# Rescheduling the convolution pipeline across the projection steps, with its intermediate moved to PSUM and most of the bias-table work moved to the second block

A Trainium2 kernel in Tile, reviewed for correctness before it was run.

## The reference

~~~python
import math
import jax, jax.numpy as jnp
from jax import lax
import numpy as np
D_MODEL = 1024
BATCH = 1
SEQ = 2048
DEPTH = 1
GRID_W = 64
CTX_LEN = 256
MIX_DIM = D_MODEL
ATT_DIM = MIX_DIM // 2
CONV_DIM = MIX_DIM - ATT_DIM
HEAD_DIM = 64
N_HEADS = ATT_DIM // HEAD_DIM
NA_ROWS = 8
NA_COLS = 16
CONV_WIDTH = 31
D_FF = 4 * D_MODEL
IN_PROJ_DIM = 3 * ATT_DIM + 2 * CONV_DIM
N_MOD = 6
ROPE_BASE = 10000.0
EPS = 1e-6
kernel_name = 'hymba_na_conformer_dit_block'
def rms_norm(x, g):
    xf = x.astype(jnp.float32)
    y = xf * lax.rsqrt(jnp.mean(xf * xf, axis=-1, keepdims=True) + EPS)
    return (y * g.astype(jnp.float32)).astype(x.dtype)
def modulate(h, shift, scale):
    return h * (1 + scale) + shift
def split_heads(t):
    b, l, _ = t.shape
    return t.reshape(b, l, N_HEADS, HEAD_DIM)
def split_proj(p):
    q = split_heads(p[..., :ATT_DIM])
    k = split_heads(p[..., ATT_DIM:2 * ATT_DIM])
    v = split_heads(p[..., 2 * ATT_DIM:3 * ATT_DIM])
    u = p[..., 3 * ATT_DIM:]
    return q, k, v, u
def rope_half(xh, pos):
    n_pairs = xh.shape[-1] // 2
    inv_freq = ROPE_BASE ** (-jnp.arange(n_pairs, dtype=jnp.float32) / n_pairs)
    ang = pos.astype(jnp.float32)[:, None] * inv_freq[None, :]
    cos = jnp.cos(ang)[None, :, None, :]
    sin = jnp.sin(ang)[None, :, None, :]
    x1 = xh[..., :n_pairs].astype(jnp.float32)
    x2 = xh[..., n_pairs:].astype(jnp.float32)
    return jnp.concatenate([x1 * cos - x2 * sin, x2 * cos + x1 * sin], axis=-1).astype(xh.dtype)
def axial_rope(x, row_pos, col_pos):
    half = HEAD_DIM // 2
    return jnp.concatenate([rope_half(x[..., :half], row_pos),
                            rope_half(x[..., half:], col_pos)], axis=-1)
def conformer_conv(u, kernel, bias, ln_g, ln_b):
    a, b = jnp.split(u, 2, axis=-1)
    h = a * jax.nn.sigmoid(b)
    pad = CONV_WIDTH // 2
    h = lax.conv_general_dilated(h, kernel[:, None, :].astype(h.dtype), window_strides=(1,),
                                 padding=[(pad, pad)], dimension_numbers=('NWC', 'WIO', 'NWC'),
                                 feature_group_count=CONV_DIM) + bias
    hf = h.astype(jnp.float32)
    mu = jnp.mean(hf, axis=-1, keepdims=True)
    var = jnp.mean(jnp.square(hf - mu), axis=-1, keepdims=True)
    hn = (hf - mu) * lax.rsqrt(var + EPS) * ln_g + ln_b
    return jax.nn.silu(hn).astype(u.dtype)
def sq_relu_mlp(h, w1, w2):
    return jnp.square(jax.nn.relu(h @ w1)) @ w2
def context_attention(q, k, v):
    b, lc = q.shape[0], q.shape[1]
    s = jnp.einsum('bqhd,bkhd->bhqk', q, k).astype(jnp.float32) * HEAD_DIM ** -0.5
    p = jax.nn.softmax(s, axis=-1).astype(v.dtype)
    o = jnp.einsum('bhqk,bkhd->bqhd', p, v)
    return o.reshape(b, lc, ATT_DIM)
def neighbourhood_attention(q_rot, q, k_rot, v, k_ctx, v_ctx, rpb):
    b, l, h, dh = q.shape
    rows = l // GRID_W
    kr = min(NA_ROWS, rows)
    scale = dh ** -0.5
    q_rot_g = q_rot.reshape(b, rows, GRID_W, h, dh).transpose(1, 0, 2, 3, 4)
    q_g = q.reshape(b, rows, GRID_W, h, dh).transpose(1, 0, 2, 3, 4)
    k_g = k_rot.reshape(b, rows, GRID_W, h, dh)
    v_g = v.reshape(b, rows, GRID_W, h, dh)
    row_start = np.clip(np.arange(rows) - kr // 2, 0, rows - kr).astype(np.int32)
    col_start = np.clip(np.arange(GRID_W) - NA_COLS // 2, 0, GRID_W - NA_COLS)
    col_idx = (col_start[:, None] + np.arange(NA_COLS)[None, :]).astype(np.int32)
    col_off = (col_idx - np.arange(GRID_W)[:, None] + (NA_COLS - 1)).astype(np.int32)
    rpb_cols = rpb[:, :, col_off]
    def one_row(args):
        qr_rot, qr, r, rs = args
        k_rows = lax.dynamic_slice_in_dim(k_g, rs, kr, axis=1)
        v_rows = lax.dynamic_slice_in_dim(v_g, rs, kr, axis=1)
        kw = k_rows[:, :, col_idx]
        vw = v_rows[:, :, col_idx]
        row_off = rs + jnp.arange(kr) - r + (NA_ROWS - 1)
        bias = rpb_cols[:, row_off].transpose(0, 2, 1, 3)
        s_win = jnp.einsum('bqhd,biqjhd->bhqij', qr_rot, kw).astype(jnp.float32) * scale
        s_win = (s_win + bias.astype(jnp.float32)[None]).reshape(b, h, GRID_W, kr * NA_COLS)
        s_ctx = jnp.einsum('bqhd,bchd->bhqc', qr, k_ctx).astype(jnp.float32) * scale
        p = jax.nn.softmax(jnp.concatenate([s_win, s_ctx], axis=-1), axis=-1).astype(v.dtype)
        p_win = p[..., :kr * NA_COLS].reshape(b, h, GRID_W, kr, NA_COLS)
        p_ctx = p[..., kr * NA_COLS:]
        return (jnp.einsum('bhqij,biqjhd->bqhd', p_win, vw)
                + jnp.einsum('bhqc,bchd->bqhd', p_ctx, v_ctx))
    out = lax.map(one_row, (q_rot_g, q_g, jnp.arange(rows, dtype=jnp.int32), jnp.asarray(row_start)))
    return out.transpose(1, 0, 2, 3, 4).reshape(b, l, h * dh)
def setup_inputs(seed: int = 0) -> dict:
    key = jax.random.key(seed)
    ks = jax.random.split(key, 18)
    n = jax.random.normal
    return {
        'x': n(ks[0], (BATCH, SEQ, D_MODEL), jnp.float32),
        'c': n(ks[1], (BATCH, D_MODEL), jnp.float32),
        'ctx': n(ks[2], (BATCH, CTX_LEN, D_MODEL), jnp.float32),
        'c_ctx': n(ks[3], (D_MODEL,), jnp.float32),
        'w_ada': n(ks[4], (DEPTH, D_MODEL, N_MOD * D_MODEL), jnp.float32) * (0.5 * D_MODEL ** -0.5),
        'b_ada': 0.02 * n(ks[5], (DEPTH, N_MOD * D_MODEL), jnp.float32),
        'norm1_g': 1.0 + 0.02 * n(ks[6], (DEPTH, D_MODEL), jnp.float32),
        'norm2_g': 1.0 + 0.02 * n(ks[7], (DEPTH, D_MODEL), jnp.float32),
        'w_in': n(ks[8], (DEPTH, D_MODEL, IN_PROJ_DIM), jnp.float32) * D_MODEL ** -0.5,
        'dw_kernel': n(ks[9], (DEPTH, CONV_WIDTH, CONV_DIM), jnp.float32) * CONV_WIDTH ** -0.5,
        'dw_bias': 0.02 * n(ks[10], (DEPTH, CONV_DIM), jnp.float32),
        'conv_ln_g': 1.0 + 0.02 * n(ks[11], (DEPTH, CONV_DIM), jnp.float32),
        'conv_ln_b': 0.02 * n(ks[12], (DEPTH, CONV_DIM), jnp.float32),
        'rpb': 0.5 * n(ks[13], (DEPTH, N_HEADS, 2 * NA_ROWS - 1, 2 * NA_COLS - 1), jnp.float32),
        'w_out': n(ks[14], (DEPTH, MIX_DIM, D_MODEL), jnp.float32) * MIX_DIM ** -0.5,
        'w_mlp1': n(ks[15], (DEPTH, D_MODEL, D_FF), jnp.float32) * D_MODEL ** -0.5,
        'w_mlp2': n(ks[16], (DEPTH, D_FF, D_MODEL), jnp.float32) * D_FF ** -0.5,
        'final_g': 1.0 + 0.02 * n(ks[17], (D_MODEL,), jnp.float32),
    }
def reference(x, c, ctx, c_ctx, w_ada, b_ada, norm1_g, norm2_g, w_in, dw_kernel, dw_bias,
              conv_ln_g, conv_ln_b, rpb, w_out, w_mlp1, w_mlp2, final_g):
    l = x.shape[1]
    t = jnp.arange(l, dtype=jnp.int32)
    row_pos = t // GRID_W
    col_pos = t % GRID_W
    silu_c = jax.nn.silu(c)
    silu_cc = jax.nn.silu(c_ctx)[None]
    for i in range(DEPTH):
        last = i == DEPTH - 1
        mod_x = (silu_c @ w_ada[i] + b_ada[i])[:, None, :]
        mod_c = (silu_cc @ w_ada[i] + b_ada[i])[:, None, :]
        sh1, sc1, g1, sh2, sc2, g2 = jnp.split(mod_x, N_MOD, axis=-1)
        csh1, csc1, cg1, csh2, csc2, cg2 = jnp.split(mod_c, N_MOD, axis=-1)
        hx = modulate(rms_norm(x, norm1_g[i]), sh1, sc1)
        hc = modulate(rms_norm(ctx, norm1_g[i]), csh1, csc1)
        qx, kx, vx, ux = split_proj(hx @ w_in[i])
        if last:
            kvc = hc @ w_in[i][:, ATT_DIM:3 * ATT_DIM]
            kc, vc = split_heads(kvc[..., :ATT_DIM]), split_heads(kvc[..., ATT_DIM:])
        else:
            qc, kc, vc, uc = split_proj(hc @ w_in[i])
        qx_rot = axial_rope(qx, row_pos, col_pos)
        kx_rot = axial_rope(kx, row_pos, col_pos)
        attn_x = neighbourhood_attention(qx_rot, qx, kx_rot, vx, kc, vc, rpb[i])
        conv_x = conformer_conv(ux, dw_kernel[i], dw_bias[i], conv_ln_g[i], conv_ln_b[i])
        x_new = x + g1 * (jnp.concatenate([attn_x, conv_x], axis=-1) @ w_out[i])
        hx2 = modulate(rms_norm(x_new, norm2_g[i]), sh2, sc2)
        x_new = x_new + g2 * sq_relu_mlp(hx2, w_mlp1[i], w_mlp2[i])
        if not last:
            attn_c = context_attention(qc, kc, vc)
            conv_c = conformer_conv(uc, dw_kernel[i], dw_bias[i], conv_ln_g[i], conv_ln_b[i])
            ctx = ctx + cg1 * (jnp.concatenate([attn_c, conv_c], axis=-1) @ w_out[i])
            hc2 = modulate(rms_norm(ctx, norm2_g[i]), csh2, csc2)
            ctx = ctx + cg2 * sq_relu_mlp(hc2, w_mlp1[i], w_mlp2[i])
        x = x_new
    return rms_norm(x, final_g)
_drawn_inputs = setup_inputs
def setup_inputs(seed=0):
    import zlib
    import numpy as np
    out = dict(_drawn_inputs(seed))
    spreads = {}
    factors = {'ctx': 3.104,
     'norm1_g': 8.0,
     'norm2_g': 15.718,
     'dw_bias': 24.769,
     'conv_ln_g': 36.202,
     'conv_ln_b': 39.105,
     'rpb': 7.564,
     'final_g': 22.438}
    for name, (base, spread) in spreads.items():
        noise = np.random.default_rng([zlib.crc32(name.encode()), seed]).standard_normal(out[name].shape)
        drawn = base * np.exp(spread * noise) if base else spread * noise
        out[name] = __import__('jax').numpy.asarray(drawn.astype(out[name].dtype))
    for name, factor in factors.items():
        out[name] = (out[name] * factor).astype(out[name].dtype)
    return out
~~~

## The kernel before

This version passed the check below.

Parts that the change does not touch are left out, as marked.

~~~python
from collections import deque
from contextlib import ExitStack
import numpy as np
import concourse.bass as bass
import concourse.tile as tile
from concourse import mybir
from concourse.masks import make_identity
from concourse._compat import with_exitstack
F32 = mybir.dt.float32
F32R = mybir.dt.float32r
BF16 = mybir.dt.bfloat16
AF = mybir.ActivationFunctionType
ALU = mybir.AluOpType
PSUM = bass.MemoryType.PSUM
DRAM = bass.MemoryType.DRAM
P = 128
D = 1024
S = 2048
CTX = 256
ROWS, W = 32, 64
HD = 64
FF = 4096
CW = 31
PAD = CW // 2
NKR, NKC = 8, 16
NEG = -1e30
EPS = 1e-6
KD = D // P
TB = 4
BLK = 1024
NB = S // BLK
CL = P - CW + 1
NCB = -(-S // CL)
HR = CL * (NCB - 1) + P
@with_exitstack
def hybrid_layer(ctx: ExitStack, tc: tile.TileContext, a: dict, out: bass.AP):
    nc = tc.nc
    TE, VE, SE, GE, SY = nc.tensor, nc.vector, nc.scalar, nc.gpsimd, nc.sync
    const = ctx.enter_context(tc.tile_pool(name="const", bufs=1))
    ring = ctx.enter_context(tc.tile_pool(name="ring", bufs=1))
    ps = ctx.enter_context(tc.tile_pool(name="ps", bufs=1, space=PSUM))
    dr = ctx.enter_context(tc.tile_pool(name="dr", bufs=1, space=DRAM))
    pall = ps.tile([P, 4096], F32, name="pall")
    free_ps = deque(range(4))
    def psA(name, hold=None):
        i = free_ps.popleft()
        (free_ps if hold is None else hold).append(i)
        return pall[:, i * 1024:(i + 1) * 1024]
    def raw(name, dt=F32):
        return ring.tile([P, 1024], dt, tag="R", bufs=4, name=name)
    def wtile(name):
        return ring.tile([P, 1024], F32R, tag="W", bufs=8, name=name)
    n_t = [0]
    def ttile(name, pool=None):
# ... lines 55 to 57 left out
        return pool.tile([P, 4096], F32R, tag="T", bufs=2, name=name)
    def gtile(shape, dt, name):
        return ring.tile(shape, dt, tag="G", bufs=4, name=name)
    def f(t):
        return t.bitcast(F32)
    def split_w(src_ap, kdim, name, eng=None):
        r = raw(name + "r")
        rv = r.rearrange("p (k n) -> p k n", k=kdim)
# ... lines 66 to 75 left out
    q_d = dr.tile([4, 2, 2, P, S], F32, name="q_d")
    k_d = dr.tile([4, P, S + CTX], F32, name="k_d")
    VW = ROWS * 40
    v_d = dr.tile([2 * VW + CTX, 2 * 512], F32, name="v_d")
    at_d = dr.tile([4, 2, P, S], F32, name="at_d")
    cv_d = dr.tile([4, P, S], F32, name="cv_d")
    h_d = dr.tile([HR, 512], F32, name="h_d")
    xn_d = dr.tile([S, D], F32, name="xn_d")
    xm_d = dr.tile([S - TB * P, D], F32, name="xm_d")
    xc_d = dr.tile([CTX, D], F32, name="xc_d")
    g_d = dr.tile([3, D], F32, name="g_d")
    rp_d = dr.tile([120, 96], F32, name="rp_d")
    ZL = 120 * 96 + 96
    z_d = dr.tile([32 * ZL + 16384], F32, name="z_d")
    tf_d = dr.tile([8, 2, 32, 15 * 40], F32, name="tf_d")
    ti_d = dr.tile([8, 2, 32, 14 * 40], F32, name="ti_d")
    bias_d = [dr.tile([16, 4, 32, n], F32, name=f"bias_d{i}") for i, n in enumerate((320, 440, 320))]
    ident = const.tile([P, P], F32, name="ident")
    ones = const.tile([P, P], F32, name="ones")
    epst = const.tile([P, 1], F32, name="epst")
    vcol = const.tile([P, 8], F32, name="vcol")
    sil = const.tile([P, 16], F32, name="sil")
    rst = const.tile([P, 16], F32, name="rst")
    tbp = ExitStack()
    tb_ = tbp.enter_context(tc.tile_pool(name="tb", bufs=1))
    ip = ExitStack()
    pa = ip.enter_context(tc.tile_pool(name="pa", bufs=1))
# ... lines 103 to 115 left out
    def x_tile(name):
        return pa.tile([P, D], F32, tag="x", bufs=4, name=name)
# ... lines 118 to 134 left out
    gb = pa.tile([P, D], F32, tag="H", bufs=3, name="gb")
# ... lines 136 to 147 left out
    pm = [psA("pmS", pm_held), psA("pmC", pm_held)]
    pk = psA("pdwk")
    TE.transpose(pk[:, 128:144], crow, ident[:16, :16])
    SE.activation(sil, pk[:, 128:144], AF.Silu)
    silb = sil.rearrange("p (j k) -> p k j", j=2).unsqueeze(3).broadcast_to([P, KD, 2, 64])
    silh = pa.tile([P, KD, P], F32R, tag="cos", name="silh")
    sill = pa.tile([P, KD, P], F32R, tag="sin", name="sill")
# ... lines 155 to 157 left out
    for hf in (1, 0):
        for n in range(2):
            TE.matmul(pm[hf][:, n * 512:(n + 1) * 512], ones[0:1, :], brow[hf][:, n * 512:(n + 1) * 512],
                      start=True, stop=False)
    def ada_step(hf, k):
        src = wts[hf, k // 4][:, k % 4, :]
        wh, wl = wtile(f"wah{k}{hf}"), wtile(f"wal{k}{hf}")
        SE.copy(wh, src)
        (GE if k % 3 == 1 else VE).tensor_tensor(wl, src, f(wh), ALU.subtract)
        for n in range(2):
            sl = slice(n * 512, (n + 1) * 512)
# ... lines 169 to 172 left out
    def norm_mod(tiles, A, B, name, sq=None):
        n = len(tiles)
        ss = pa.tile([P, 4], F32, tag="ss", bufs=2, name=name + "ss")
        for i, xt in enumerate(tiles):
            jk = gtile([P, D], BF16, f"{name}j{i}")
            SE.activation(jk, xt, AF.Square, accum_out=ss[:, i:i + 1])
        rstd_of(ss[:, 0:n], ss[:, 0:n])
        def scale(i):
            VE.scalar_tensor_tensor(tiles[i], tiles[i], ss[:, i:i + 1], A, ALU.mult, ALU.mult)
        def shift(i, eng=GE):
            eng.tensor_tensor(tiles[i], tiles[i], B, ALU.add)
        return scale, shift
    def trans(xt, dh, dl, name):
        pt = psA(name)
        for k in range(KD):
            TE.transpose(pt[:, k * P:(k + 1) * P], xt[:, k * P:(k + 1) * P], ident)
# ... lines 189 to 194 left out
    Ar = pa.tile([P, D], F32, name="Ar")
    Br = pa.tile([P, D], F32, name="Br")
    Ac = pa.tile([P, D], F32, tag="acc", bufs=2, name="Ac")
    Bc = pa.tile([P, D], F32, tag="acc", bufs=2, name="Bc")
    T0 = new_T("t00")
    ss0 = pa.tile([P, 4], F32, tag="ss", bufs=2, name="ss0")
# ... lines 201 to 221 left out
    def bias_start():
# ... lines 223 to 226 left out
        bt_["cm"] = pa.tile([64, 40], F32, name="cm")
        SY.dma_start(bt_["cm"], a["colmask"])
        SY.dma_start(z_d[0:32 * ZL].rearrange("(c l) -> c l", c=32)[:, 0:120 * 96],
                     rp_d.rearrange("a b -> (a b)").partition_broadcast(32))
    def bias_head(q):
        tb = gtile([64, 15, 40], F32, f"tb{q}")
        for hf in range(2):
# ... lines 234 to 253 left out
    class Mix:
        def __init__(self, u, big, sq):
            self.u, self.big, self.sq = u, big, sq
        def load(self):
            self.load_c()
            self.load_a()
# ... lines 260 to 263 left out
        def load_a(self):
# ... lines 265 to 267 left out
            for j, t in ((0, self.ar), (1, self.sq)):
                for h in range(2):
                    SY.dma_start(t[h * 64:h * 64 + 64].rearrange("p (k n) -> p k n", k=4),
                                 at_d[:, h, j * 64:j * 64 + 64, sl].rearrange("k p n -> p k n"))
            (GE if u else VE).tensor_tensor(self.ar, self.ar, self.sq, ALU.add)
        def split(self):
            u = self.u
            ah, ch = (gtile([P, 1024], F32R, f"m{i}h{u}") for i in "ac")
            al, cl = (raw(f"m{i}l{u}", F32R) for i in "ac")
            SE.copy(ah, self.ar)
            (GE if u else VE).tensor_tensor(al, self.ar, f(ah), ALU.subtract)
            VE.tensor_copy(ch, self.cx)
            VE.tensor_tensor(cl, self.cx, f(ch), ALU.subtract)
            self.hl = [(ah, al), (ch, cl)]
        def get(self, k, t):
            h, l = self.hl[k // 4]
            o = (k % 4) * 256 + t * P
            return h[:, o:o + P], l[:, o:o + P]
    w_in = a["w_in"][0]
    def load_win(segs, name):
        ws = []
        for hf in range(2):
# ... lines 290 to 297 left out
            ws.append(split_w(src, 4, f"{name}_{hf}"))
        def get(k, sl):
            h, l = ws[k // 4]
            kk = k % 4
            return (h.rearrange("p (k n) -> p k n", k=4)[:, kk, sl],
                    l.rearrange("p (k n) -> p k n", k=4)[:, kk, sl])
        return get
    bg, bgp, pe_todo, pe_later = deque(), deque(), [], []
    credit = {}
    BGP = -1000
    def pump(nv, npool):
        for i, (q, n) in enumerate(((bg, nv), (bgp, npool))):
            credit[i] = credit.get(i, 0) + n
            while q and credit[i] > 0:
                cost, fn = q.popleft()
                credit[i] -= cost
                with tc.high_priority(offset=BGP):
                    fn()
            if not q:
                credit[i] = min(credit[i], 0)
    cvc = {}
    def conv_loads():
        br = pa.tile([P, 512], F32, name="cbias")
        SY.dma_start(br, a["dw_bias"][0].partition_broadcast(P))
        dwr = gtile([CW, 512], F32, "dwr")
        SY.dma_start(dwr, a["dw_kernel"][0])
        raw_ = gtile([P, 2, 512], F32, "dftr")
        SY.dma_start(raw_[:, 0, 0:P + 2 * CL], a["dft"])
        SY.dma_start(raw_[0:CW, 1, 0:2 * P], a["dft_k"])
        z = gtile([P, 512], F32, "hz")
        VE.memset(z, 0.0)
        SY.dma_start(h_d[0:PAD], z[0:PAD])
        SY.dma_start(h_d[PAD + S:HR], z[0:HR - PAD - S])
        cvc.update(br=br, dwr=dwr, raw=raw_)
    def conv_tables():
        ab = pa.tile([P, 2, 512], F32, name="cab")
        dwr, raw_ = cvc.pop("dwr"), cvc.pop("raw")
        pt = psA("pab")
        for z in range(2):
            TE.matmul(pt[:, z * 512:(z + 1) * 512], raw_[0:CW, 1, z * P:(z + 1) * P], dwr, start=True, stop=True)
        VE.tensor_copy(ab, pt.rearrange("p (z n) -> p z n", z=2))
        hl = pa.tile([P, 2, P + 2 * CL], F32R, name="chl")
        r = raw_[:, 0, 0:P + 2 * CL]
        SE.copy(hl[:, 0, :], r)
        VE.tensor_tensor(hl[:, 1, :], r, f(hl)[:, 0, :], ALU.subtract)
        held = []
        cvc.update(ab=ab, hl=hl, held=held, ps=psA("pcv", held))
    class Conv:
        def __init__(self, i):
            self.i, self.t0 = i, i * CL
            self.n = min(CL, S - self.t0)
        def load(self):
            self.w = pa.tile([P, 2, 512], F32R, tag="H", bufs=3, name=f"cw{self.i}")
            SY.dma_start(f(self.w)[:, 0, :], h_d[self.t0:self.t0 + P])
        def split(self):
            SE.copy(self.w[:, 1, :], f(self.w)[:, 0, :])
            VE.tensor_tensor(self.w[:, 0, :], f(self.w)[:, 0, :], f(self.w)[:, 1, :], ALU.subtract)
        def fwd(self):
            i, hl, o = self.i, cvc["hl"], cvc["ps"][:, 0:512]
            mm3(o, hl[:, 0, 0:P], hl[:, 1, 0:P], self.w[:, 1, :], self.w[:, 0, :], True, True)
            y = pa.tile([P, 2, 512], F32, tag="acc", bufs=2, name=f"cy{i}")
            VE.tensor_tensor(y, o.unsqueeze(1).broadcast_to([P, 2, 512]), cvc["ab"], ALU.mult)
            self.yh = pa.tile([P, 2, 512], F32R, tag="H", bufs=3, name=f"cyh{i}")
            self.yl = pa.tile([P, 2, 512], F32R, tag="H", bufs=3, name=f"cyl{i}")
            SE.copy(self.yh, y)
            VE.tensor_tensor(self.yl, y, f(self.yh), ALU.subtract)
        def inv(self):
            i, hl, o = self.i, cvc["hl"], cvc["ps"][0:CL, 512:1024]
            for z in range(2):
                sl = slice(P + z * CL, P + (z + 1) * CL)
                mm3(o, hl[:, 0, sl], hl[:, 1, sl], self.yh[:, z, :], self.yl[:, z, :], z == 0, z == 1)
            self.o = pa.tile([CL, 512], F32, tag="acc", bufs=2, name=f"co{i}")
            st = pa.tile([CL, 10], F32, tag="cst", bufs=2, name=f"cst{i}")
            VE.tensor_tensor(self.o, o, cvc["br"][0:CL], ALU.add)
            VE.bn_stats(st[:, 0:6], self.o)
            VE.bn_aggr(st[:, 6:8], st[:, 0:6])
            rstd_of(st[:, 8:9], st[:, 7:8], 1)
            VE.tensor_scalar(self.o, self.o, st[:, 6:7], st[:, 8:9], ALU.subtract, ALU.mult)
        def turn(self):
            i, o = self.i, cvc["ps"]
            cx = pa.tile([P, 4, CL], F32, tag="ccx", bufs=1, name=f"ccx{i}")
            for k in range(4):
                TE.transpose(o[:, k * CL:(k + 1) * CL], self.o[:, k * P:(k + 1) * P], ident[:CL, :CL])
            for k in range(4):
                SE.activation(cx[:, k, :], o[:, k * CL:(k + 1) * CL], AF.Silu, bias=lnb[:, k:k + 1],
                              scale=lng[:, k:k + 1])
            SY.dma_start(cv_d[:, :, self.t0:self.t0 + self.n].rearrange("k p n -> p k n"), cx[:, :, 0:self.n])
    cvs = [Conv(i) for i in range(NCB)]
    cv_pos = [0]
    def conv_at(d, last):
        i = cv_pos[0] - d
        if 0 <= i < last and not hasattr(cvs[i], f"did{d}"):
            setattr(cvs[i], f"did{d}", True)
            (Conv.inv, Conv.turn)[d - 1](cvs[i])
    def conv_end(last):
        i = cv_pos[0]
        if i < last:
            cvs[i].split()
            cvs[i].fwd()
            if i + 1 < last:
                cvs[i + 1].load()
        cv_pos[0] += 1
    def ada_chunk(ch):
        box = {}
        def load(i):
            n, k = i // KD, i % KD
            r = pa.tile([P, 512], F32, tag="wr", bufs=2, name=f"wr{ch}_{i}")
            SY.dma_start(r, wada[k * P:(k + 1) * P, ch * D + n * 512:ch * D + (n + 1) * 512])
            box[i] = r
        def step(i):
            if i == 0:
                box["a"] = pa.tile([P, D], F32, tag="ada", bufs=1, name=f"ada{ch}")
                load(0)
                return
            if i < 2 * KD:
                load(i)
            r = box.pop(i - 1)
            n, k = (i - 1) // KD, (i - 1) % KD
            acc = box["a"][:, n * 512:(n + 1) * 512]
            if k == 0:
                VE.tensor_scalar(acc, r, sil[:, 0:1], None, ALU.mult)
            else:
                VE.scalar_tensor_tensor(acc, r, sil[:, k:k + 1], acc, ALU.mult, ALU.add)
            if i == 2 * KD:
                pe_todo.append(finish)
        def finish():
            acc = box["a"]
            pg = psA(f"pg{ch}")
            for n in range(2):
                TE.matmul(pg[0:1, n * 512:(n + 1) * 512], ones[:, 0:1], acc[:, n * 512:(n + 1) * 512],
                          start=True, stop=True)
            br = pa.tile([1, D], F32, tag="m1", bufs=2, name=f"br{ch}")
            SY.dma_start(br, a["b_ada"][:, ch * D:(ch + 1) * D])
            VE.tensor_tensor(br, pg[0:1, :], br, ALU.add)
            row = {2: 0, 4: 1, 3: 2}[ch]
            if ch == 4:
                gr = gtile([1, D], F32, "gr")
                SY.dma_start(gr, a["norm2_g"])
                VE.scalar_tensor_tensor(br, br, 1.0, gr, ALU.add, ALU.mult)
            SY.dma_start(g_d[row:row + 1, :], br)
        return [(0.6, lambda i=i: step(i)) for i in range(2 * KD + 1)]
    TH = [T0, None]
    def x_half(b, hf):
        tiles = []
        for i in range(4):
            if b == 0 and i < 2:
                xt = pa.tile([P, D], F32, tag="H", bufs=3, name=f"x{b}{hf}{i}")
            elif b == 0 and i == 2:
                xt = pa.tile([P, D], F32, tag="m1", bufs=2, name=f"x{b}{hf}{i}")
            elif b == 0:
                xt = pa.tile([P, D], F32, tag="ada", bufs=1, name=f"x{b}{hf}{i}")
            else:
                xt = x_tile(f"x{b}{hf}{i}")
            t0 = b * BLK + hf * 512 + i * P
            SY.dma_start(xt, xin[t0:t0 + P, :])
            tiles.append(xt)
        return tiles
    def norm_half(tiles, b, hf):
        scale, shift = norm_mod(tiles, Ar, Br, f"n{b}{hf}")
        for i in range(4):
            scale(i)
            shift(i)
        return tiles
    def trans_half(tiles, b, hf, which=range(4)):
        if which[0] == 0:
            TH[hf] = new_T(f"t{b}{hf}")
        for i in which:
            sl = slice(i * P, (i + 1) * P)
            trans(tiles[i], TH[hf][0][:, :, sl], TH[hf][1][:, :, sl], f"tr{b}{hf}{i}")
    groups = []
    for b in range(NB):
        for ct in range(4):
            groups.append((b, "u", ct, [(1536 + ct * P, P), (2048 + ct * P, P)]))
        for sec in range(2):
            for gq in range(2):
# ... lines 473 to 480 left out
    def rope_store(b, sec, gq, hf, pt):
        nm = f"{b}{sec}{gq}{hf}"
        cosT, sinT = tabs[b]
        tok = b * BLK + hf * 512
        ps2 = pt.rearrange("p (j n) -> p j n", j=2)
        sw = gtile([P, 2, 512], F32, "sw" + nm)
        m1 = pa.tile([P, 2, 512], F32, tag="m1", bufs=2, name="m1" + nm)
# ... lines 488 to 490 left out
        if sec == "k":
            VE.scalar_tensor_tensor(m1, ps2, HD ** -0.5, cs, ALU.mult, ALU.mult)
            VE.scalar_tensor_tensor(sw, sw, HD ** -0.5, sn, ALU.mult, ALU.mult)
            GE.tensor_tensor(m1, m1, sw, ALU.add)
            for j in range(2):
                SY.dma_start(k_d[gq * 2 + j][:, tok:tok + 512], m1[:, j, :])
            return
        VE.tensor_tensor(m1, ps2, cs, ALU.mult)
        for u, src in ((0, ps2), (1, m1)):
            if u == 1:
                GE.tensor_tensor(sw, sw, sn, ALU.mult)
                GE.tensor_tensor(m1, m1, sw, ALU.add)
            h = gtile([P, 2, 512], F32R, f"qh{nm}{u}")
            l = gtile([P, 2, 512], F32R, f"ql{nm}{u}")
            for j in range(2):
                for g in range(2):
                    sv = src[:, j, g * 256:(g + 1) * 256].rearrange("p (r h c) -> p h r c", r=4, h=2)
                    hv, lv = (t[:, j, g * 256:(g + 1) * 256].rearrange("p (h r c) -> p h r c", r=4, h=2) for t in (h, l))
                    SE.copy(hv, sv)
                    (VE if u == 0 else GE).tensor_tensor(lv, sv, f(hv), ALU.subtract)
            for hd in range(2):
                for z, t in ((0, h), (1, l)):
                    SY.dma_start(q_d[gq * 2:gq * 2 + 2, hd, u, z * 64:z * 64 + 64, tok:tok + 512].rearrange(
                        "j p n -> p j n"), f(t)[hd * 64:hd * 64 + 64])
    def v_tiles(gets, row, wget, gv, nm):
        pt = psA("pv" + nm)
        for i, get in enumerate(gets):
            for k in range(KD):
                lh, ll = get(k)
                rh, rl = wget(k, slice(0, 256))
                mm3(pt[:, i * 512:i * 512 + 256], lh, ll, rh, rl, k == 0, k == KD - 1)
# ... lines 522 to 527 left out
        vf = f(vt).rearrange("p i h s d -> p i (h s d)")
        if row is None:
            SY.dma_start(v_d[2 * VW:2 * VW + CTX, cols].rearrange("(i p) n -> p i n", p=P), vf)
            return
# ... lines 532 to 536 left out
        if gv == 1 and row >= ROWS - 8:
            v_last.append(store)
        else:
            store()
    square(2)
# ... lines 542 to 544 left out
    def in_order(start, engines):
        last = {}
        for i in nc.cur_bb.bb.instructions[start:]:
            if i.engine in last:
                tc.add_manual_dep(i, last[i.engine], mybir.DependencyInfo(
                    mybir.DependencyClass.NoSync, mybir.DependencyReason.DATA), reason="in_order")
            if i.engine in engines:
                last[i.engine] = i.name
    def first_x(i):
        trans(x0[i], T0[0][:, :, i * P:(i + 1) * P], T0[1][:, :, i * P:(i + 1) * P], f"tr0{i}")
    scale0(2)
    scale0(3)
    HV = [slice(0, 512), slice(512, 1024)]
# ... lines 558 to 568 left out
    row_A(Ac, 64, 64)
    free_ps.extend(pm_held)
    first_x(2)
    first_x(3)
    mix0 = Mix(0, lambda nm: gtile([P, 1024], F32, nm), None)
    NG = len(groups)
    CB0 = (BLK - P + PAD) // CL + 1
    CBS = (CB0, NCB)
    BR0 = 9
    adas = {ch: ada_chunk(ch) for ch in (2, 3, 4)}
    G0 = NG // NB
    ADA = {G0 - 1: 2, G0: 3, G0 + 2: 4}
    RATE = {"u": (5.2, 6), "q": (5.2, 4), "k": (5.2, 4), "v": (5.2, 6)}
    xt1 = xd = None
    wgets = {0: wnext}
    v_last = []
    def before(gi):
        nonlocal xt1, xd
        b, kind, idx, _ = groups[gi]
        wget = wgets[gi]
        if gi == 0:
            xt1 = norm_half(x_half(0, 1), 0, 1)
        if kind == "u" and idx == 0:
            cosT = pa.tile([P, BLK], F32, tag="cos", name=f"cos{b}")
            sinT = pa.tile([P, BLK], F32, tag="sin", name=f"sin{b}")
            SY.dma_start(cosT, a["cos_t"][:, b * BLK:(b + 1) * BLK])
            SY.dma_start(sinT, a["sin_t"][:, b * BLK:(b + 1) * BLK])
            tabs[b] = (cosT, sinT)
        if b == NB - 1 and kind == "q":
            xd = pa.tile([P, D], F32, tag="ada", bufs=1, name=f"xd{idx}")
            SY.dma_start(xd, xc_d[idx * P:(idx + 1) * P, :])
        if b == NB - 1 and kind == "v":
            v_tiles([lambda k, t=t: ctxT(k, slice(t * P, (t + 1) * P)) for t in range(2)], None,
                    wget, idx, f"c{idx}")
    def half(gi, hf):
        b, kind, idx, _ = groups[gi]
        wget = wgets[gi]
        thv, tlv = TH[hf] if TH[hf] else (None, None)
        if kind == "u":
            ct = idx
            pt = psA(f"pu{b}{ct}{hf}")
            for t in range(4):
                for k in range(KD):
                    wh, wl = wget(k, slice(0, 2 * P))
                    sl = slice(t * P, (t + 1) * P)
                    mm3(pt[:, t * 256:(t + 1) * 256], thv[:, k, sl], tlv[:, k, sl], wh, wl, k == 0, k == KD - 1)
            sg = gtile([P, 4, P], F32, f"sg{b}{ct}{hf}")
            p4 = pt.rearrange("p (t j c) -> p t j c", t=4, j=2)
            SE.activation(sg, p4[:, :, 1, :], AF.Sigmoid)
            VE.tensor_tensor(sg, p4[:, :, 0, :], sg, ALU.mult)
            t0 = PAD + b * BLK + hf * 512
            SY.dma_start(h_d[t0:t0 + 512, ct * P:(ct + 1) * P].rearrange("(t p) c -> p t c", p=P), sg)
            if ct == 3 and hf == 1:
                cv_pos[0] = (0, CB0)[b]
                cvs[cv_pos[0]].load()
                conv_end(CBS[b])
        elif kind in "qk":
            pt = psA(f"p{kind}{b}{idx}{hf}")
            for j in range(2):
                conv_at(2 - j, CBS[b])
                for k in range(KD):
                    lh, ll = wget(k, slice(j * P, (j + 1) * P))
                    mm3(pt[:, j * 512:(j + 1) * 512], lh, ll, thv[:, k, :], tlv[:, k, :], k == 0, k == KD - 1)
            rope_store(b, kind, idx, hf, pt)
            conv_end(CBS[b])
        else:
            for t2 in range(2):
                def getter(tt, thv=thv, tlv=tlv):
                    sl = slice(tt * P, (tt + 1) * P)
                    return lambda k: (thv[:, k, sl], tlv[:, k, sl])
                row = (b * BLK + hf * 512 + t2 * 256) // W
                conv_at(2 - t2, CBS[b])
                if idx == 1 and hf == 1 and b + 1 < NB:
                    trans_half(pend["x"], b + 1, 0, (2 * t2, 2 * t2 + 1))
                v_tiles([getter(2 * t2), getter(2 * t2 + 1)], row, wget, idx, f"{b}{idx}{hf}{t2}")
            conv_end(CBS[b])
        if gi == 1 and hf == 0:
            trans_half(xt1, 0, 1)
            in_order(n_start, (VE.engine, SE.engine, GE.engine))
        if kind == "v" and idx == 1 and b + 1 < NB and hf == 1:
            TH[1] = None
            pend["x"] = x_half(b + 1, 1)
        if b > 0 and kind == "u" and idx == 0 and hf == 0:
            norm_half(pend["x"], b, 1)
        if b + 1 < NB and kind == "q" and idx == 1 and hf == 0:
            norm_half(pend["x"], b + 1, 0)
        if b > 0 and kind == "u" and idx == 1 and hf == 0:
            trans_half(pend.pop("x"), b, 1)
        if gi == 0 and hf == 1:
            ts_ = []
            for i in range(2):
                xt = x_tile(f"xc{i}")
                SY.dma_start(xt, cin[i * P:(i + 1) * P, :])
                ts_.append(xt)
            scale, shift = norm_mod(ts_, Ac, Bc, "nc")
            for i in range(2):
                scale(i)
                shift(i)
                SY.dma_start(xc_d[i * P:(i + 1) * P, :], ts_[i])
        if gi == 3 and hf == 0:
            bias_start()
            bias_end()
        if 4 <= gi < 8:
            bias_head((gi - 4) * 2 + hf)
        if gi == 1 and hf == 1:
            conv_loads()
        if gi == 2 and hf == 1:
            conv_tables()
        if hf == 0 and BR0 <= gi < BR0 + 4:
            bias_rows(gi - BR0)
        todo, pe_todo[:] = list(pe_later), list(pe_todo)
        pe_later[:], pe_todo[:] = list(pe_todo), []
        for fn in todo:
            fn()
        if kind == "v" and idx == 1 and b + 1 < NB:
            pass
        else:
            pump(*RATE[kind])
    def after(gi):
        nonlocal cth
        b, kind, idx, _ = groups[gi]
        wget = wgets[gi]
        if kind == "q" and idx == 0 and b + 1 < NB:
            pend["x"] = x_half(b + 1, 0)
        if gi in ADA:
            bg.extend(adas[ADA[gi]])
        if b == NB - 1 and kind == "u" and idx == 3:
            cth = [pa.tile([P, 4, 256], F32R, tag="x", bufs=4, name=f"ct{i}") for i in range(4)]
        if b == NB - 1 and kind == "q":
            i = idx
            xt = xd
            pt = psA(f"ctp{i}")
            for k in range(KD):
                TE.transpose(pt[:, k * P:(k + 1) * P], xt[:, k * P:(k + 1) * P], ident)
            for kq in range(2):
# ... lines 704 to 706 left out
                VE.tensor_tensor(dl, pv_, f(dh), ALU.subtract)
        if b == NB - 1 and kind == "k":
            pt = psA(f"pck{idx}")
            for j in range(2):
                for k in range(KD):
# ... lines 712 to 718 left out
    KT, RAW = {}, {}
    THIRD = ((0, 342), (342, 684), (684, 1024))
# ... lines 721 to 725 left out
    def k_h(pr, hd, hf, lo=0, hi=1024):
        if (pr, hd) not in KT:
            KT[pr, hd] = ttile(f"kt{pr}{hd}")
        VE.tensor_copy(KT[pr, hd][:, hf * 1024 + lo:hf * 1024 + hi], RAW["k", pr, hd, hf][:, lo:hi])
# ... lines 730 to 735 left out
    steps = []
    for g0 in range(0, NG, NG // NB):
        steps += [(g0, 0), (g0 + 1, 0), (g0, 1), (g0 + 1, 1)]
        steps += [(gi, hf) for gi in range(g0 + 2, g0 + NG // NB) for hf in range(2)]
    steps[-4:] = [(NG - 2, 0), (NG - 1, 0), (NG - 2, 1), (NG - 1, 1)]
    for i, (gi, hf) in enumerate(steps):
        for nxt, nh in steps[i + 1:i + 3]:
            if nh == 0 and nxt not in wgets and len(wgets) < 2:
                wgets[nxt] = load_win(groups[nxt][3], f"w{nxt}")
        if hf == 0:
            before(gi)
        half(gi, hf)
        if hf == 1:
            after(gi)
            del wgets[gi]
        if i >= len(steps) - 3:
            for hd in range(2):
                if i < len(steps) - 1:
                    load_k(0, hd, i - len(steps) + 3)
                if i >= len(steps) - 2:
                    k_h(0, hd, i - len(steps) + 2)
                    k_l(0, hd, i - len(steps) + 2)
    while bg or bgp or pe_todo or pe_later:
        pump(1, 1)
# ... lines 760 to 774 left out
    SE_ = SC0 + CTX
    at = ExitStack()
    ap = at.enter_context(tc.tile_pool(name="ap", bufs=1, reuse_waits="tile"))
    KC, VC, QT, VT, BT = {}, {}, {}, {}, {}
# ... lines 779 to 784 left out
    def typ(g):
        return 0 if g == 0 else (2 if g == 7 else 1)
    def load_kc(pr):
        vc = ap.tile([P, 2, 2, P], F32R, tag="vc", bufs=2, name=f"vc{pr}")
        SY.dma_start(f(vc), v_d[2 * VW:2 * VW + CTX, pr * 256:(pr + 1) * 256].rearrange("(c p) (h s) -> p c h s", p=P, h=2))
        VC[pr] = vc
        for hd in range(2):
            r = ap.tile([P, 256], F32, tag="kcr", bufs=2, name=f"kcr{pr}{hd}")
# ... lines 793 to 795 left out
    def kc_h(pr, hd):
        KC[pr, hd] = ap.tile([P, 2, 256], F32R, tag="kc", bufs=4, name=f"kc{pr}{hd}")
# ... lines 798 to 817 left out
    def side(p, fk, fc, fw):
        pr, w = p // 16, p % 16
        if 2 <= w < 14:
            j, third = (w - 2) // 3, THIRD[(w - 2) % 3]
            if pr < 3:
                fk(pr + 1, j % 2, j // 2, *third)
            else:
                fw(4 + j, *third)
        elif w >= 14 and pr < 3:
            fc(pr + 1, w - 14)
    def load_q(pr, hf, g):
        q = ap.tile([P, 2, 2, P], F32R, tag="q", bufs=4, name=f"q{pr}{hf}{g}")
# ... lines 830 to 839 left out
    def load_v(pr, hf, g):
        for key, r, n in chunks(hf, g)[0]:
            key = (pr, *key)
            if key in VT:
                continue
            own = len(key) == 4
            n = 40 * min(3, ROWS - r)
            VT[key] = v = ap.tile([P, 2, P], F32R, tag="vo" if own else "v", bufs=8 if own else 12,
# ... lines 848 to 850 left out
    bias_t = deque(ring.tile([P, 1024], F32, tag="W", bufs=8, name=f"bias{i}") for i in range(8))
# ... lines 852 to 865 left out
    score_t = deque(ap.tile([P, SE_], F32, name=f"sb{i}") for i in range(7))
# ... lines 867 to 870 left out
    TW = psA("tw", held)
    TX = psA("tx", held)
    groups_ = [(pr, hf, g) for pr in range(4) for g in range(8) for hf in range(2)]
    NP = len(groups_)
    def qk(p, hd):
# ... lines 876 to 878 left out
        q, kt, kc = QT[pr, hf, g], KT[pr, hd], KC[pr, hd]
        s = psA(f"s{p}_{hd}")
        for z in range(2):
            win = kt[:, z * 2048:(z + 1) * 2048].rearrange("p (r c) -> p r c", c=W)[
                :, r0:r0 + nr, hf * 24:hf * 24 + 40]
            TE.matmul(s[:, 512 - nw:512], q[:, hd, 1, :], win, start=(z == 0), stop=(z == 1))
        for z in range(2):
            TE.matmul(s[:, 512:768], q[:, hd, 0, :], kc[:, z, :], start=(z == 0), stop=(z == 1))
        st_[p, hd] = {"s": s, "c0": SC0 - nw, "ch": chunks(hf, g)}
    def addmax(p, hd):
        pr, hf, g = groups_[p]
# ... lines 890 to 894 left out
        mn = ap.tile([P, 1], F32, tag="mn", bufs=4, name=f"mn{p}_{hd}")
# ... lines 896 to 898 left out
    def expo(p, hd):
        d = st_[p, hd]
        c0, pb = d["c0"], d["pb"]
        d["sm"] = ap.tile([P, 1], F32, tag="sm", bufs=4, name=f"sm{p}_{hd}")
        SE.activation(pb[:, c0:SE_], pb[:, c0:SE_], AF.Exp, bias=d["mn"], scale=-1.0, accum_out=d["sm"])
    def recip(p, hd):
        d = st_[p, hd]
        d["ri"] = ap.tile([P, 1], F32, tag="ri", bufs=4, name=f"ri{p}_{hd}")
# ... lines 907 to 911 left out
    def tr_win(p, hd):
        d = st_[p, hd]
        c0, pb = d["c0"] - 40 * d["ch"][1], d["pb"]
        t = TW[:, hd * 512:(hd + 1) * 512]
        for ch in range(len(d["ch"][0])):
            TE.transpose(t[0:120, ch * P:(ch + 1) * P], pb[:, c0 + 120 * ch:c0 + 120 * ch + 120], ident)
    def win_h(p, hd):
        d = st_[p, hd]
        nch = len(d["ch"][0])
        d["pw"] = gtile([P, 4, 2, P], F32R, f"pw{p}_{hd}")
        d["tv"] = TW[0:120, hd * 512:hd * 512 + nch * P].rearrange("p (c n) -> p c n", c=nch)
        SE.copy(d["pw"][0:120, 0:nch, 0, :], d["tv"])
    def win_l(p, hd):
        d = st_[p, hd]
        pw, nch = d["pw"], len(d["ch"][0])
        VE.tensor_tensor(pw[0:120, 0:nch, 1, :], d["tv"], f(pw)[0:120, 0:nch, 0, :], ALU.subtract)
    TC = TX[:, 0:512].rearrange("p (c n) -> p c n", c=4)
    def tr_ctx(p):
        for hd in range(2):
            pb = st_[p, hd]["pb"]
            for ch in range(2):
                TE.transpose(TC[:, 2 * hd + ch, :], pb[:, SC0 + P * ch:SC0 + P * ch + P], ident)
    def ctx_h(p):
        st_[p, "pc"] = pc = ap.tile([P, 4, 2, P], F32R, tag="pc", bufs=2, name=f"pc{p}")
# ... lines 936 to 939 left out
    def pvm(p, hd):
# ... lines 941 to 943 left out
        o = TX[:, 512 + hd * 256:768 + hd * 256]
        for ch, (key, _, n) in enumerate(d["ch"][0]):
            TE.matmul(o, VT[(pr, *key)][0:n, hd, :], pw[0:n, ch, :, :], start=(ch == 0), stop=False)
        for ch in range(2):
            TE.matmul(o, vc[:, ch, hd, :], pc[:, 2 * hd + ch, :, :], start=False, stop=(ch == 1))
    def out_b(p):
        st_.pop((p, "pc"))
        st_[p, "ob"] = ob = ap.tile([P, 2, 256], F32, tag="ob", bufs=1, name=f"ob{p}")
        SE.copy(ob, TX[:, 512:1024].rearrange("p (j n) -> p j n", j=2))
    def fold(p):
        pr, hf, g = groups_[p]
        ob = st_.pop((p, "ob")).rearrange("p h (s r c) -> p h s r c", s=2, r=4)
        if hf == 0:
            st_["ao"] = ap.tile([P, 2, 4, W], F32, tag="ao", bufs=2, name=f"ao{p}")
# ... lines 958 to 963 left out
    OPS = {"C": ctx_h, "c": ctx_l, "X": tr_ctx, "B": out_b, "F": fold,
# ... lines 965 to 969 left out
    CYCLE = (
# ... lines 971 to 975 left out
    NEED = {"X": [("N0", 0), ("N1", 0), ("c", 1)], "C": [("X", 0), ("V0", 2), ("V1", 2)], "c": [("C", 0)],
# ... lines 977 to 1066 left out
    xq = ctx.enter_context(tc.tile_pool(name="xq", bufs=1, reuse_waits="tile"))
    XN = TB * 64
    def new_X(b):
        return {n + z: xq.tile([P, kt, XN], F32R, tag=n + z, bufs=1, name=f"x{n}{z}{b}")
                for z in "hl" for n, kt in (("a", 8), ("b", 4), ("t", 16))}
    XOP = {"11": ("a", 0), "21": ("a", 4), "22": ("b", 0), "t1": ("t", 0), "t2": ("t", 4), "t3": ("t", 8),
# ... lines 1073 to 1094 left out
    mp = ctx.enter_context(tc.tile_pool(name="mp", bufs=1, reuse_waits="tile"))
    def tmp(name):
        return mp.tile([P, D], F32, tag="tmp", bufs=2, name=name)
    def row(name):
        return mp.tile([P, D], F32, tag="row", bufs=3, name=name)
    def acc(name):
        return mp.tile([P, D], F32, tag="ac", bufs=TB, name=name)
    def stile(shape, name):
        return mp.tile(shape, F32, tag="s", bufs=3, name=name)
    def xs_tile(name):
        return mp.tile([P, 2, 4, 64], F32, tag="xs", bufs=2, name=name)
    def ctile(name):
        return mp.tile([P, 2, 2, XN], F32, tag="c", bufs=1, name=name)
# ... lines 1108 to 1111 left out
    HK = 5
# ... lines 1113 to 1119 left out
    X = new_X(0)
# ... lines 1121 to 1178 left out
    NC = FF // 256
    NBL = S // (TB * P)
    CX = [NC - 1] * (NBL - 1) + [NC - 3]
# ... lines 1182 to 1268 left out
    def second(b, c, hid, w2s):
        for tt in range(TB):
# ... lines 1271 to 1294 left out
            if c == NC - 1:
                ss = mp.tile([P, 1], F32, tag="ssf", bufs=2, name=f"ssf{t}")
# ... lines 1297 to 1300 left out
    def last_tile(t, po_, ac):
        ss = mp.tile([P, 2], F32, tag="ssl", bufs=1, name="ssl")
# ... lines 1303 to 1313 left out
    for i, (b, c) in enumerate(steps):
# ... lines 1315 to 1327 left out
        if c == NC - 1 and b + 1 < NBL:
            X = new_X(b + 1)
# ... lines 1330 to 1338 left out
_INS = ['x', 'c', 'ctx', 'c_ctx', 'w_ada', 'b_ada', 'norm1_g', 'norm2_g', 'w_in', 'dw_kernel', 'dw_bias',
# ... lines 1340 to 1369 left out
def kernel(**inputs):
# ... lines 1371 to 1378 left out
    for name, arr in named.items():
        arrays[f"in_{name}"] = arr
        args[name] = nc.dram_tensor(f"in_{name}", arr.shape, _mybir.dt.from_np(arr.dtype), kind="ExternalInput").ap()
    out = nc.dram_tensor("out_0", (1, S, D), F32, kind="ExternalOutput").ap()
# ... lines 1383 to 1387 left out
~~~

## The change

The change spreads the 21 convolution windows over both projection blocks with an explicit table `ENTER`, which maps a step number to a window, so that windows also run beside the gate ("u") steps. The product of spectrum and filter goes into a rotating PSUM chunk instead of an SBUF "acc" tile. The per-head bias-table construction moves to the start of the second block, the `b_ada` row is fetched before it is needed, and some shift adds move to VectorE. The aim is a more even load on the engines with the same arithmetic.

~~~diff
--- before.py
+++ after.py
@@ -354,9 +354,9 @@
             VE.tensor_tensor(self.w[:, 0, :], f(self.w)[:, 0, :], f(self.w)[:, 1, :], ALU.subtract)
         def fwd(self):
             i, hl, o = self.i, cvc["hl"], cvc["ps"][:, 0:512]
             mm3(o, hl[:, 0, 0:P], hl[:, 1, 0:P], self.w[:, 1, :], self.w[:, 0, :], True, True)
-            y = pa.tile([P, 2, 512], F32, tag="acc", bufs=2, name=f"cy{i}")
+            y = psA(f"cy{i}").rearrange("p (z n) -> p z n", z=2)
             VE.tensor_tensor(y, o.unsqueeze(1).broadcast_to([P, 2, 512]), cvc["ab"], ALU.mult)
             self.yh = pa.tile([P, 2, 512], F32R, tag="H", bufs=3, name=f"cyh{i}")
             self.yl = pa.tile([P, 2, 512], F32R, tag="H", bufs=3, name=f"cyl{i}")
             SE.copy(self.yh, y)
@@ -382,22 +382,21 @@
                 SE.activation(cx[:, k, :], o[:, k * CL:(k + 1) * CL], AF.Silu, bias=lnb[:, k:k + 1],
                               scale=lng[:, k:k + 1])
             SY.dma_start(cv_d[:, :, self.t0:self.t0 + self.n].rearrange("k p n -> p k n"), cx[:, :, 0:self.n])
     cvs = [Conv(i) for i in range(NCB)]
-    cv_pos = [0]
-    def conv_at(d, last):
-        i = cv_pos[0] - d
-        if 0 <= i < last and not hasattr(cvs[i], f"did{d}"):
-            setattr(cvs[i], f"did{d}", True)
+    now = [0]
+    def conv_at(d):
+        i = ENTER.get(now[0] - d)
+        if i is not None:
             (Conv.inv, Conv.turn)[d - 1](cvs[i])
-    def conv_end(last):
-        i = cv_pos[0]
-        if i < last:
+    def conv_end():
+        i = ENTER.get(now[0])
+        if i is not None:
             cvs[i].split()
             cvs[i].fwd()
-            if i + 1 < last:
-                cvs[i + 1].load()
-        cv_pos[0] += 1
+        i = ENTER.get(now[0] + 1)
+        if i is not None:
+            cvs[i].load()
     def ada_chunk(ch):
         box = {}
         def load(i):
             n, k = i // KD, i % KD
@@ -418,17 +417,18 @@
                 VE.tensor_scalar(acc, r, sil[:, 0:1], None, ALU.mult)
             else:
                 VE.scalar_tensor_tensor(acc, r, sil[:, k:k + 1], acc, ALU.mult, ALU.add)
             if i == 2 * KD:
+                box["b"] = pa.tile([1, D], F32, tag="m1", bufs=2, name=f"br{ch}")
+                SY.dma_start(box["b"], a["b_ada"][:, ch * D:(ch + 1) * D])
                 pe_todo.append(finish)
         def finish():
             acc = box["a"]
             pg = psA(f"pg{ch}")
             for n in range(2):
                 TE.matmul(pg[0:1, n * 512:(n + 1) * 512], ones[:, 0:1], acc[:, n * 512:(n + 1) * 512],
                           start=True, stop=True)
-            br = pa.tile([1, D], F32, tag="m1", bufs=2, name=f"br{ch}")
-            SY.dma_start(br, a["b_ada"][:, ch * D:(ch + 1) * D])
+            br = box["b"]
             VE.tensor_tensor(br, pg[0:1, :], br, ALU.add)
             row = {2: 0, 4: 1, 3: 2}[ch]
             if ch == 4:
                 gr = gtile([1, D], F32, "gr")
@@ -455,9 +455,9 @@
     def norm_half(tiles, b, hf):
         scale, shift = norm_mod(tiles, Ar, Br, f"n{b}{hf}")
         for i in range(4):
             scale(i)
-            shift(i)
+            shift(i, VE if b and hf and i % 2 else GE)
         return tiles
     def trans_half(tiles, b, hf, which=range(4)):
         if which[0] == 0:
             TH[hf] = new_T(f"t{b}{hf}")
@@ -571,13 +571,14 @@
     first_x(2)
     first_x(3)
     mix0 = Mix(0, lambda nm: gtile([P, 1024], F32, nm), None)
     NG = len(groups)
-    CB0 = (BLK - P + PAD) // CL + 1
-    CBS = (CB0, NCB)
-    BR0 = 9
+    G0 = NG // NB
+    NS0 = 2 * G0
+    ENTER = {n: i for i, n in enumerate([*range(12, 20), 22, 24, *range(27, 30), *range(31, 39)])}
+    assert len(ENTER) == NCB
+    BR0 = G0 + 4
     adas = {ch: ada_chunk(ch) for ch in (2, 3, 4)}
-    G0 = NG // NB
     ADA = {G0 - 1: 2, G0: 3, G0 + 2: 4}
     RATE = {"u": (5.2, 6), "q": (5.2, 4), "k": (5.2, 4), "v": (5.2, 6)}
     xt1 = xd = None
     wgets = {0: wnext}
@@ -607,8 +608,10 @@
         if kind == "u":
             ct = idx
             pt = psA(f"pu{b}{ct}{hf}")
             for t in range(4):
+                if t % 2 == 0:
+                    conv_at(2 - t // 2)
                 for k in range(KD):
                     wh, wl = wget(k, slice(0, 2 * P))
                     sl = slice(t * P, (t + 1) * P)
                     mm3(pt[:, t * 256:(t + 1) * 256], thv[:, k, sl], tlv[:, k, sl], wh, wl, k == 0, k == KD - 1)
@@ -617,32 +620,29 @@
             SE.activation(sg, p4[:, :, 1, :], AF.Sigmoid)
             VE.tensor_tensor(sg, p4[:, :, 0, :], sg, ALU.mult)
             t0 = PAD + b * BLK + hf * 512
             SY.dma_start(h_d[t0:t0 + 512, ct * P:(ct + 1) * P].rearrange("(t p) c -> p t c", p=P), sg)
-            if ct == 3 and hf == 1:
-                cv_pos[0] = (0, CB0)[b]
-                cvs[cv_pos[0]].load()
-                conv_end(CBS[b])
+            conv_end()
         elif kind in "qk":
             pt = psA(f"p{kind}{b}{idx}{hf}")
             for j in range(2):
-                conv_at(2 - j, CBS[b])
+                conv_at(2 - j)
                 for k in range(KD):
                     lh, ll = wget(k, slice(j * P, (j + 1) * P))
                     mm3(pt[:, j * 512:(j + 1) * 512], lh, ll, thv[:, k, :], tlv[:, k, :], k == 0, k == KD - 1)
             rope_store(b, kind, idx, hf, pt)
-            conv_end(CBS[b])
+            conv_end()
         else:
             for t2 in range(2):
                 def getter(tt, thv=thv, tlv=tlv):
                     sl = slice(tt * P, (tt + 1) * P)
                     return lambda k: (thv[:, k, sl], tlv[:, k, sl])
                 row = (b * BLK + hf * 512 + t2 * 256) // W
-                conv_at(2 - t2, CBS[b])
+                conv_at(2 - t2)
                 if idx == 1 and hf == 1 and b + 1 < NB:
                     trans_half(pend["x"], b + 1, 0, (2 * t2, 2 * t2 + 1))
                 v_tiles([getter(2 * t2), getter(2 * t2 + 1)], row, wget, idx, f"{b}{idx}{hf}{t2}")
-            conv_end(CBS[b])
+            conv_end()
         if gi == 1 and hf == 0:
             trans_half(xt1, 0, 1)
             in_order(n_start, (VE.engine, SE.engine, GE.engine))
         if kind == "v" and idx == 1 and b + 1 < NB and hf == 1:
@@ -664,13 +664,13 @@
             for i in range(2):
                 scale(i)
                 shift(i)
                 SY.dma_start(xc_d[i * P:(i + 1) * P, :], ts_[i])
-        if gi == 3 and hf == 0:
+        if gi == G0 - 2 and hf == 1:
             bias_start()
             bias_end()
-        if 4 <= gi < 8:
-            bias_head((gi - 4) * 2 + hf)
+        if G0 <= gi < G0 + 4:
+            bias_head((gi - G0) * 2 + hf)
         if gi == 1 and hf == 1:
             conv_loads()
         if gi == 2 and hf == 1:
             conv_tables()
@@ -738,8 +738,9 @@
         steps += [(g0, 0), (g0 + 1, 0), (g0, 1), (g0 + 1, 1)]
         steps += [(gi, hf) for gi in range(g0 + 2, g0 + NG // NB) for hf in range(2)]
     steps[-4:] = [(NG - 2, 0), (NG - 1, 0), (NG - 2, 1), (NG - 1, 1)]
     for i, (gi, hf) in enumerate(steps):
+        now[0] = i
         for nxt, nh in steps[i + 1:i + 3]:
             if nh == 0 and nxt not in wgets and len(wgets) < 2:
                 wgets[nxt] = load_win(groups[nxt][3], f"w{nxt}")
         if hf == 0:
~~~

## The check

The check is the build for the chip, then a run in the instruction-level simulator with its race detector on. The run must end, and the outputs must be finite and agree with the reference within bounds. The ways it can end:

A. it passes
B. a data race: two accesses to the same memory (SBUF, PSUM or DRAM) that nothing orders, a PSUM bank conflict among them
C. a semaphore race: a wait that different increments can meet, or an increment or clear that is not ordered with a wait and can change what the wait sees
D. deadlock or hang: instructions wait on each other for ever, whether the build finds the cycle, the simulator stops, or the run times out
E. NaN or inf turns up in an output or on the way
F. wrong values: finite, but they differ from the reference by more than the check allows
G. a read of memory that was never written or still holds another tile's data, or an access out of bounds
H. the build refuses the kernel: no space, an operand or instruction that the hardware rules do not allow, or a check of the builder such as low-precision accumulation
I. the chip stops the program with an error

## The review, before the run

**Step count against the convolution stages (least trusted).** A window takes three stages. `conv_end` runs `split` and `fwd` at its entry step n, `conv_at(1)` runs `inv` at n+1, and `conv_at(2)` runs `turn` at n+2. Both look up `ENTER.get(now[0] - d)`.

Each group covers 256 of the 2560 projection columns, so a block has 4 u, 2 q, 2 k and 2 v groups. That gives `NG` = 20 and `G0` = 10. `steps` holds 20 entries per block, 40 in all, so `now[0] = i` runs from 0 to 39.

`CL` is 98 and `NCB` is ceil(2048/98) = 21. The entry steps are 12..19 (8), 22, 24, 27..29 (3) and 31..38 (8). That is 21, so `assert len(ENTER) == NCB` holds. The assert counts windows but does not bound the last entry.

- Window 19 enters at 37, runs `inv` at 38 and `turn` at 39.
- Window 20 enters at 38 and runs `inv` at 39. Its `turn` needs step 40, which does not exist.

The old code entered window 10 at step 27 and window 20 at step 37, so its last `turn` fell exactly on step 39. It needed no flush after the loop, and the diff adds none. Unchanged lines cannot use `now`, and they cannot call the new `conv_at(d)` under the old signature.

`turn` holds the only visible store to `cv_d`: `SY.dma_start(cv_d[:, :, self.t0:self.t0 + self.n]...`. For window 20, `t0` is 1960 and `n` is 88, so columns 1960..2047 of all four planes are never written. `Mix` takes 256 tokens at a time. The last one covers 1792..2047, and `self.cx` then feeds `VE.tensor_copy(ch, self.cx)` and the output projection. The simulator's fill for unwritten memory is NaN, so the bad read would also surface as non-finite values.

**`y` in PSUM.** `psA` pops and re-appends a chunk, and with the convolution's chunk held three rotate. `y` is consumed inside `fwd`, and every access goes through the one tile `pall`, so reuse is ordered. Later matmul groups begin with start set, so VectorE's data there is harmless. The output is fp32. Each VectorE instruction has one PSUM tensor input (`o`, then `y`), which meets the rule in the Trainium skill's "PSUM — Partial Sum Buffer". Safe.

**`H` and `acc` slots.** The order stays w, yh, yl, then the next w, over three slots. `inv` of the previous window comes before the next `fwd`. `acc` now carries only `co` after `Ac` and `Bc`. Safe.

**`m1` and `ada` slots.** `br4` is allocated around step 27 and used by `finish` at step 29. The rope tiles of steps 28 and 29 share the other `m1` slot, and neither needs `finish`. `xd` waits for the ada accumulator as it did before. No cycle found.

**`h_d` reads.** Windows 0..9 need rows below 1039, all from block 0. Window 10 reads rows 980..1107 and loads at the end of step 26, after all four first-half u stores of block 1 (steps 20, 21, 24, 26). Window 11 and later load from step 27 on, after the last u store. Safe.

**u-step ordering.** `conv_at(2 - t // 2)` at t = 0 and t = 2 gives `turn` of the older window, then `inv`. Both use the held chunk, not `pt`. Safe.

**Bias tables.** `bias_start` runs at step 17, the heads run in groups 10..13 and the rows in groups 14..17. Heads 1 and 2 swap order because of the interleaved steps. `bias_head` is indexed by head, though part of its body is not shown. Probably safe.

**Shift on VectorE.** It is the same add on another engine, ordered by Tile. Safe.

The first fault is the consumption of the unwritten tail of `cv_d`. The main doubt is whether it is reported as an unwritten read or as NaN.

A 0.08, B 0.01, C 0.01, D 0.05, E 0.34, F 0.04, G 0.44, H 0.03, I 0.00

Forecast: G

## The result

The version produced NaN or inf.

~~~text
NonfiniteError: cv_d_71 has 45056 nan elements, 34.375%
~~~

## The repair

A later version passed the same check. Against the failing version:

~~~diff
--- before.py
+++ after.py
@@ -568,19 +568,19 @@
         VE.tensor_tensor(x0[i], x0[i], Br, ALU.add)
     row_A(Ac, 64, 64)
     free_ps.extend(pm_held)
     first_x(2)
     first_x(3)
     mix0 = Mix(0, lambda nm: gtile([P, 1024], F32, nm), None)
     NG = len(groups)
     G0 = NG // NB
     NS0 = 2 * G0
-    ENTER = {n: i for i, n in enumerate([*range(12, 20), 22, 24, *range(27, 30), *range(31, 39)])}
+    ENTER = {n: i for i, n in enumerate([*range(12, 20), 22, 24, *range(27, 38)])}
     assert len(ENTER) == NCB
     BR0 = G0 + 4
     adas = {ch: ada_chunk(ch) for ch in (2, 3, 4)}
     ADA = {G0 - 1: 2, G0: 3, G0 + 2: 4}
     RATE = {"u": (5.2, 6), "q": (5.2, 4), "k": (5.2, 4), "v": (5.2, 6)}
     xt1 = xd = None
     wgets = {0: wnext}
     v_last = []
     def before(gi):
~~~

## Why

The fault is the schedule table `ENTER = {n: i for i, n in enumerate([*range(12, 20), 22, 24, *range(27, 30), *range(31, 39)])}`. Its last entry leaves the last convolution window without its final stage.

A window runs over three steps. At its entry step n, `conv_end` calls `split` and `fwd`. At n+1, `conv_at(1)` calls `inv`, and at n+2, `conv_at(2)` calls `turn`. Both later stages are found through `i = ENTER.get(now[0] - d)`, and `now[0] = i` is set once per entry of `steps`.

There are 20 groups of two halves, so the steps run from 0 to 39. An entry step may therefore be at most 37. The table gives 8 + 2 + 3 + 8 = 21 entries, and the last, window 20, enters at 38:

- step 38: `split` and `fwd`
- step 39: `inv`
- step 40: `turn`, a step that does not exist

`ENTER.get` never meets that case, so nothing complains. `assert len(ENTER) == NCB` counts windows and does not bound the last one.

Only `turn` is seen to store to `cv_d`, in `SY.dma_start(cv_d[:, :, self.t0:self.t0 + self.n]...`. For window 20, `t0` is 20 × 98 = 1960 and `n` is min(98, 88) = 88. Columns 1960 to 2047 of all four planes of 128 partitions stay unwritten.

The tool's figures fit this exactly. 4 × 128 × 88 is 45056, the reported count. 34.375% makes the checked set 131072 elements, which is 4 × 128 × 256. That is a 256-token slice of `cv_d`, and in the last slice, 1792 to 2047, 88 of 256 columns is 34.375%. The NaN is the simulator's fill for memory that was never written. The check stopped on the scratch tensor rather than on an output.

The repair changes one line, to `[*range(12, 20), 22, 24, *range(27, 38)]`. It closes the gap at step 30 and drops 38. The count stays 8 + 2 + 11 = 21. Window 10 still enters at 27, and window 20 now enters at 37, with `inv` at 38 and `turn` at 39. This is a cure: the missing store is issued. It also restores the second-block entry steps 27 to 37 of the version before the change.

The rest of the change stays in the version that passed: the PSUM `y`, the early `b_ada` fetch, the moved bias tables, the `shift` on VectorE and the convolution stages in "u" steps. None of these is the fault.

The evidence does not settle which line performs the read, because the body of `load_c` is left out. It also does not settle what step 30 was kept free for, or what closing it costs in time. A flush after the loop that calls `turn` for window 20 would be another way to issue the store (not run).

## On a chip

It would do harm on a chip: the store is missing from the program itself, so the last 88 tokens would take their convolution half from whatever the scratch DRAM held, and the output rows for those tokens would very likely be wrong with no error. This rests on the code; nothing shown says what that DRAM would contain.

## The review in hindsight

The review found the cause and chose the wrong letter: G at 0.44 against E at 0.34. The deciding step was working the table to its end: "Window 20 enters at 38 and runs `inv` at 39. Its `turn` needs step 40, which does not exist." It also named the columns, 1960 to 2047, and the 256-token slice that reads them.

The slip was in the last step, from cause to report. It wrote "The main doubt is whether it is reported as an unwritten read or as NaN" and leaned to the former. Yet it had already written that "The simulator's fill for unwritten memory is NaN". `cv_d` is a single DRAM tile that no visible code reallocates, so the columns belonged to no earlier tile, and a refusal over stale tile data did not apply. In this run the missing data in the live tile showed up as the fill. With the slice in hand, the share 88/256 could have been stated as well.

## What to carry to other kernels

When a software pipeline is driven by a step table, add the depth of the later stages to the last entry and compare it with the last step. An assert on the number of entries does not test this, and a stage that falls due after the last step is dropped silently, because its lookup is not made at all. In this simulator, a part of a live DRAM scratch tile that was never written was reported as NaN, and dividing the NaN count by the tile's other dimensions (4 × 128) gave the number of missing columns.
